# A change to a kernel

A Trainium2 kernel in raw Bass. Each change is traced through the code before it is run; then its result is given, and at the end why.

## The inputs

From the reference program:

~~~python
D_MODEL = 1024
BATCH = 1
SEQ = 512
DEPTH = 1
N_GROUPS = 4
GROUP_WIDTH = D_MODEL // N_GROUPS
HEAD_DIM = 64
GROUP_HEADS = GROUP_WIDTH // HEAD_DIM
CONV_CH = GROUP_WIDTH
CONV_WIDTH = 3
NSA_HEADS = GROUP_HEADS
CMP_LEN = 32
CMP_STRIDE = 16
SLC_LEN = 64
N_SLC = 16
WINDOW = 512
CMP_HIDDEN = GROUP_WIDTH
MLA_HEADS = GROUP_HEADS
Q_LORA = 3 * GROUP_WIDTH // 4
KV_LORA = GROUP_WIDTH // 2
NOPE_DIM = HEAD_DIM
ROPE_DIM = HEAD_DIM // 2
V_DIM = HEAD_DIM
ROPE_THETA = 10000.0
SB_HEADS = GROUP_HEADS
N_BUCKETS = 32
MAX_DISTANCE = 128
D_FF = 4 * D_MODEL
Q_BLOCK = 128
EPS = 1e-6
A_SIZES = [CONV_CH] * 3
NSA_SIZES = [NSA_HEADS * HEAD_DIM] + [HEAD_DIM] * 6 + [3 * NSA_HEADS]
MLA_SIZES = [Q_LORA, KV_LORA, ROPE_DIM]
SB_SIZES = [SB_HEADS * HEAD_DIM] * 3
IN_SIZES = A_SIZES + NSA_SIZES + MLA_SIZES + SB_SIZES
IN_COLS = sum(IN_SIZES)
f32 = jnp.float32
MEM_LEN = 256
HG_HEADS = 4
HG_KEY_DIM = 128
HG_VAL_DIM = 128
HG_KW = HG_HEADS * HG_KEY_DIM
HG_CHUNK = 64
def setup_inputs(seed=0):
    out = dict(first_inputs(seed))
    for name, value in second_inputs(seed + 1).items():
        if name != "x":
            out[name + "_2"] = value
    return out
def setup_inputs(seed=0):
    import zlib
    import numpy as np
    out = dict(_drawn_inputs(seed))
    spreads = {}
    factors = {'conv_b': 6.658,
     'nsa_q_norm': 8.0,
     'nsa_k_norm': 8.0,
     'mla_q_a_norm': 7.111,
     'mla_kv_norm': 5.164,
     'mla_q_norm': 7.855,
     'mla_k_norm': 7.165,
     'out_norm_w': 3.592,
     'norm2_w': 3.543,
     'norm_mix_2': 8.0,
     'lower_bounds_2': 8.0,
     'hg_norm_2': 8.0,
     'attn_sink_2': 8.0,
     'norm_mem_2': 8.0,
     'norm_mem_kv_2': 8.0,
     'norm_ffn_2': 20.468,
     'conv_b_2': 56.433,
     'final_norm_2': 8.039}
    for name, (base, spread) in spreads.items():
        noise = np.random.default_rng([zlib.crc32(name.encode()), seed]).standard_normal(out[name].shape)
        drawn = base * np.exp(spread * noise) if base else spread * noise
        out[name] = __import__('jax').numpy.asarray(drawn.astype(out[name].dtype))
    for name, factor in factors.items():
        out[name] = (out[name] * factor).astype(out[name].dtype)
    return out
~~~

## The kernel

This version passes the check below. Parts that the changes do not touch are left out, as marked.

~~~python
import math
from contextlib import ExitStack
import numpy as np
import concourse.bass as bass
from concourse import mybir
ALU = mybir.AluOpType
ACT = mybir.ActivationFunctionType
AX_X = mybir.AxisListType.X
F32 = mybir.dt.float32
F32R = mybir.dt.float32r
I32 = mybir.dt.int32
U32 = mybir.dt.uint32
P = 128
S = 512
D = 1024
TT = S // P
KT = D // P
# ... lines 18 to 32 left out
def make_consts():
    parts = {}
    eye = np.eye(P, dtype=np.float32)
    parts["ident"] = eye
    parts["ones"] = np.ones((P, P), np.float32)
    parts["blk64"] = np.kron(np.eye(2), np.ones((64, 64))).astype(np.float32)
    row, col = np.arange(P)[:, None], np.arange(P)[None, :]
    parts["suffix"] = (row >= col).astype(np.float32)
    parts["strict"] = (row < col).astype(np.float32)
    parts["neg_strict"] = np.where(row < col, 0, MASKED).astype(np.float32)
    j = np.arange(S)[None, :]
    parts["causal"] = np.where(j <= row + (S - P), 0, MASKED).astype(np.float32)
# ... lines 45 to 48 left out
    parts["turn96"] = turn[:, :96]
# ... lines 50 to 54 left out
    parts["cos96"], parts["sin96"] = cos96, sin96
    j = np.arange(3 * P)[None, :] - P
    parts["band"] = np.where(np.abs(j - row) <= P, 0, MASKED).astype(np.float32)
# ... lines 58 to 65 left out
    parts["turn16"] = turn
    parts["rate"] = rate
    for n in range(5):
        w = 1 << n
        same = (row // (2 * w)) == (col // (2 * w))
        parts[f"lv{n}"] = (same & ((row // w) != (col // w))).astype(np.float32)
    t = np.arange(S)[None, :] + 0 * row
    parts["carryf"] = (t % P != 0).astype(np.float32)
    parts["carryb"] = (t % P != P - 1).astype(np.float32)
    at, where = 0, {}
    for name, a in parts.items():
# ... lines 77 to 85 left out
    return np.ascontiguousarray(np.concatenate(list(parts.values()), 1)), where, hot
# ... lines 87 to 92 left out
def two_blocks(nc, A, out):
    consts, where, _ = make_consts()
    ctx = ExitStack()
    with ctx:
# ... lines 97 to 158 left out
        bank = [ctx.enter_context(nc.psum_tensor(f"bank{i}", [P, S], F32)) for i in range(8)]
# ... lines 160 to 221 left out
        exp_out = sem("exp_out")
        prob_out = sem("prob_out")
        trans_mm = sem("trans_mm")
        trans_act = sem("trans_act")
        trans_dve = sem("trans_dve")
        pv_mm = sem("pv_mm")
# ... lines 228 to 248 left out
        def load(name, *parts):
            load_at[name] = len(loads)
            loads.append(parts)
# ... lines 252 to 263 left out
        load("mem", (D, 0, cut(A["mem_2"][0], 0, 256, 0, D)))
# ... lines 265 to 329 left out
        def use_banks(*banks):
            turn_of["banks"], turn_of["next"] = banks, 0
        def plan(name, who, load_name=None, ends=False, in_bank=None):
            if in_bank is None:
                in_bank = turn_of["banks"][turn_of["next"] % len(turn_of["banks"])]
                turn_of["next"] += 1
            bank_at[name] = in_bank
            tile_before[name] = tile_in.get(in_bank)
            tile_in[in_bank] = name
            tile_at[name] = len(tiles)
            tiles.append((name, who))
            if ends:
                released[load_at[load_name]] = ("tile", len(tiles))
# ... lines 343 to 353 left out
        plan("cq0", "dve", in_bank=4)
        plan_bias(0, "strip")
        plan("cq1", "dve", in_bank=5)
# ... lines 357 to 381 left out
        for i in range(4):
            plan(f"m{i}", "act", "mem", i == 3)
# ... lines 384 to 388 left out
        plan("hid0", "dve", in_bank=6)
# ... lines 390 to 393 left out
        plan("hid1", "dve", in_bank=6)
        plan("s_k1", "dve")
        plan("vc", "dve", in_bank=2)
        plan("s_v0", "dve", in_bank=4)
        plan("svt0", "dve", in_bank=2)
        plan("s_v1", "dve", in_bank=4)
        plan("svt1", "dve", in_bank=2)
# ... lines 401 to 403 left out
        use_banks(2, 4)
        for m in range(8):
            plan(f"memk{m}", "act", f"mkv{m // 2}", m % 2 == 1)
        use_banks(4, 6)
        for i in range(4):
            plan(f"memv{i}", "dve", f"mkv{4 + i}", True)
        use_banks(0, 1, 2, 3)
# ... lines 411 to 416 left out
        def plan_down(name):
            for m in range(KT):
                plan(f"{name}{m}", "dve", in_bank=m if m >= 4 else None)
# ... lines 420 to 426 left out
        split("cq0", "m_q", 0)
        split("cq1", "m_q", P, 108)
        split("ckv", "m_kv", 0)
        split("nv", "m_kv", P)
        split("kcvc", "n_k", 0)
        split("kskw", "n_k", P)
        for t in ("n_q", "a_c", "a_u", "a_b", "s_q", "s_k", "s_v"):
            for i in range(2):
                split(f"{t}{i}", t, P * i)
        for m in range(8):
            split(f"wo{m}", f"out{m // 2}", (m % 2) * P)
        for m in range(32):
            split(f"up{m}", f"up{m // 2}", (m % 2) * P)
        split_rows("wd", "down", 32, "dn")
        for h in range(4):
            plan(f"qa{h}", "dve", f"p{10 + h // 2}", h % 2 == 1)
        plan("ka", "dve")
        plan("va", "dve", "p12", True)
        use_banks(0, 1)
        for h in range(4):
            plan(f"qr{h}", "dve", f"p{h // 2}", h % 2 == 1)
            if h == 0:
                plan("vat", "dve", in_bank=2)
        for g in range(8):
            plan(f"z{g}", "act", f"p{2 + g // 2}", g % 2 == 1)
        for h in range(4):
            plan(f"v{h}", "act", f"p{6 + h // 2}", h % 2 == 1)
            plan(f"vt{h}", "dve", in_bank=bank_at[f"v{h}"])
        for h in range(4):
            plan(f"g{h}", "dve", f"p{8 + h // 2}", h % 2 == 1)
        use_banks(4, 5)
        for m in range(8):
            plan(f"ga{m}", "act", f"ga{m // 2}", m % 2 == 1)
            plan(f"gr{m}", "act", f"gr{m // 2}", m % 2 == 1)
            plan(f"att{m}", "dve", f"ba{m // 2}", m % 2 == 1, in_bank=7)
        use_banks(0, 1, 2, 3)
        for m in range(8):
            plan(f"rec{m}", "dve", f"br{m // 4}", m % 4 == 3)
# ... lines 465 to 473 stand in the diff
            plan(f"u2_{2 * i}", "dve")
            plan(f"u2_{2 * i + 1}", "dve", f"u2_{i}", True)
        plan_down("d2n")
        for h in range(4):
            split(f"qa{h}", f"p{10 + h // 2}", (h % 2) * P)
        split("ka", "p12", 0)
        split("va", "p12", P)
        for n, first in (("qr", 0), ("z", 2), ("v", 6), ("g", 8)):
            for h in range(8 if n == "z" else 4):
                split(f"{n}{h}", f"p{first + h // 2}", (h % 2) * P)
        for m in range(8):
            for n in ("ga", "gr"):
                split(f"{n}{m}", f"{n}{m // 2}", (m % 2) * P)
        for n, load_name in (("mx", "mix"), ("memq", "mem_q"), ("memo", "mem_o")):
            for m in range(8):
                split(f"{n}{m}", f"{load_name}{m // 2}", (m % 2) * P)
        for i in range(11):
            for n in ("g2_", "u2_"):
                for j in range(2):
                    split(f"{n}{2 * i + j}", f"{n}{i}", j * P)
        split_rows("we", "d2_", 22, "d2n")
        def count(who, n):
            return sum(w == who for _, w in tiles[:n])
        def taken(eng, name):
            n = tile_at[name]
            who = tiles[n][1]
            eng.wait_ge(taken_act if who == "act" else taken_dve, count(who, n + 1))
        def open_tile(eng, name):
            if tile_before[name]:
                taken(eng, tile_before[name])
            return bank[bank_at[name]]
        def filled(eng, name):
            eng.wait_ge(tile_filled, tile_at[name] + 1)
            return bank[bank_at[name]]
        def wait_released(eng, i):
            kind, value = released[i]
            eng.wait_ge({"tile": tile_filled, "split": w_split, "cmp": cmp_read}[kind], value)
        def raw_part(name):
# ... lines 512 to 526 left out
        def round_weights(eng, upto):
            while next_part["act"] <= w_part_at[upto]:
# ... lines 529 to 531 left out
                if name not in LAST_PARTS and pair_at[name] >= PAIRS:
# ... lines 533 to 535 left out
                    else:
                        filled(eng, last)
# ... lines 538 to 540 left out
        def ahead(eng, name):
            i = min(w_part_at[name] + PAIRS, *(w_part_at[e] for e in PHASE_ENDS if w_part_at[e] >= w_part_at[name]))\
                if name not in PHASE_ENDS else w_part_at[name]
            round_weights(eng, part_names[i])
# ... lines 545 to 677 left out
        add_big("mem", xt, nt, "nmem")
# ... lines 679 to 694 left out
        def fin_sums(eng, src, first=False, last=False):
# ... lines 696 to 702 left out
        def fin_turn(eng, half, t, ks):
# ... lines 704 to 708 left out
            for k in ks:
                eng.wait_ge(fin_gained, 4 * half + k + 1)
                ins = nc.tensor.transpose(b[:, k * P:(k + 1) * P], ar(8 + 4 * half + k)[:, t * P:(t + 1) * P], ident)
            if KT // 2 - 1 in ks:
# ... lines 713 to 781 left out
        def gained_high(eng, name, k, last_tile=None):
# ... lines 783 to 793 left out
        def nt_free(eng, name, k):
            if k == KT - 1:
                filled(eng, name)
# ... lines 797 to 822 left out
            eng.wait_ge(part_high, split_src_at[name] + 1)
            nc.vector.tensor_tensor(low, src, high.bitcast(F32), ALU.subtract).then_inc(part_out, 1)
        def in_parts(eng, name):
            eng.wait_ge(part_out, split_src_at[name] + 1)
        def round_hidden(eng, name, parts, n, before, up, ready=None, then=None):
            for k in range(n):
                if k >= 8:
                    eng.wait_ge(hidden_used, before + k - 7)
                else:
                    nt_free(eng, f"{up}{n - 1}", k)
                if ready:
                    eng.wait_ge(ready, k + 1)
                else:
                    taken(eng, f"{up}{k}")
                part_round(eng, f"{name}{k}")
                if k == 3 and then:
                    then()
                if k >= 3:
                    round_weights(eng, f"{parts}{k - 1}")
            round_weights(eng, f"{parts}{n - 1}")
        units = []
        for hp in range(2):
            for h in (2 * hp, 2 * hp + 1):
                for qt in range(TT):
                    for kind in ("cmp", "slc", "win"):
                        units.append((kind, h, qt))
        N_NSA = len(units)
        for h in range(4):
            for qt in range(TT):
                units.append(("mla", h, qt))
        N_B1 = len(units)
        for h in range(8):
            for qt in range(TT):
                units.append(("gqa", h, qt))
        N_GQA = len(units)
        for h in range(4):
            for qt in range(TT):
                units.append(("mem", h, qt))
# ... lines 861 to 876 stand in the diff
            return GQA_TILES[n // 2] if n >= 0 and n % 2 == 0 and n // 2 < len(GQA_TILES) else None
        def key_tiles(u):
            kind, h, qt = units[u]
            if kind == "gqa":
                return list(range(max(0, qt - 1), min(TT - 1, qt + 1) + 1))
            if kind == "mem":
                return [0, 1]
            if kind == "cmp":
                return [0]
            return list(range(qt + 1))
        def width(u):
            return N_CMP if units[u][0] == "cmp" else P * len(key_tiles(u))
        def head_rows(h):
            return slice(64 * (h % 2), 64 * (h % 2) + 64)
        def pv_last(u):
            kind, h, qt = units[u]
            return kind not in ("cmp", "slc") and h % 2 == 1 and qt == TT - 1
        def out_group(u):
            kind, h, qt = units[u]
            return {"cmp": 0, "slc": 0, "win": 0, "mla": 2, "gqa": 6, "mem": 10}[kind] + (
                2 * h if kind == "mem" else h // 2)
        def scores(eng, u):
            kind, h, qt = units[u]
            if kind == "gqa":
                eng.wait_ge(score_sh, u - 1)
# ... lines 902 to 908 stand in the diff
            w, qs = width(u), slice(qt * P, (qt + 1) * P)
            if kind in ("cmp", "slc", "win"):
                keys = {"cmp": kc, "slc": ar(KS2), "win": ar(KW2)}[kind][:, 0:w]
                last = nc.tensor.matmul(b[:, 0:w], query(h)[:, qs], keys, start=True, stop=True)
            elif kind == "mla":
                last = nc.tensor.matmul(b[:, 0:w], ar(MQ + h)[0:96, qs], ar(MK + h)[0:96, 0:w], start=True, stop=True)
            elif kind == "gqa":
                k0 = key_tiles(u)[0] * P
                last = nc.tensor.matmul(b[:, 0:w], ar(QA + h // 2)[:, qs], KA[2 * (h // 4) + h % 2][:, k0:k0 + w],
                                        start=True, stop=True)
            else:
                for i in range(2):
                    last = nc.tensor.matmul(b[:, 0:w], ar(MEMQ + 2 * h + i)[:, qs], mem_k[:, 2 * h + i, :],
                                            start=i == 0, stop=i == 1)
            last.then_inc(score_mm, 1)
        SCALE = {"cmp": 64 ** -0.5, "slc": 64 ** -0.5, "win": 64 ** -0.5, "mla": 96 ** -0.5, "gqa": 64 ** -0.5,
                 "mem": 256 ** -0.5}
        def prob_buffer(u):
            return (tile(prob, 0), tile(prob, 1), tile(sq, 2), tile(sq, 3))[u % 4]
        def prob_of(u):
            return prob_buffer(u)[:, 0:width(u)]
        def shift(eng, u):
            kind, h, qt = units[u]
            scale, w = SCALE[kind], width(u)
            b = score_bank(u)
            nm = nmax[:, u % 4:u % 4 + 1]
            eng.wait_ge(score_mm, u + 1)
            if u >= 4:
                eng.wait_ge(trans_mm, u - 3)
            if kind in ("cmp", "mem"):
                link(eng, "dve", nc.vector.tensor_reduce(nm, b[:, 0:w], AX_X, ALU.max))
                nc.vector.tensor_scalar(nm, nm, -scale, NO_KEY, ALU.mult, ALU.min).then_inc(score_sh, 1)
                return
            if kind in ("slc", "win"):
                add = strips[:, h * S + (TT - 1 - qt) * P:(h + 1) * S]
            elif kind == "mla":
                add = const("causal")[:, (TT - 1 - qt) * P:S]
            else:
                k0 = (key_tiles(u)[0] - qt + 1) * P
# ... lines 948 to 953 left out
        def exps(eng, u):
            kind, h, qt = units[u]
# ... lines 956 to 958 left out
            if kind in ("cmp", "mem"):
                nc.scalar.activation(prob_of(u), b[:, 0:width(u)], ACT.Exp, bias=nm, scale=SCALE[kind],
                                     accum_out=total).then_inc(exp_out, 1)
# ... lines 962 to 964 left out
            nc.scalar.activation(prob_of(u), prob_of(u), ACT.Exp, bias=nm, scale=-1.0,
                                 accum_out=total).then_inc(exp_out, 1)
        def normalise(eng, u):
            kind, h, qt = units[u]
            total, inv = rsum[:, u % 4:u % 4 + 1], rinv[:, u % 4:u % 4 + 1]
            eng.wait_ge(exp_out, u + 1)
# ... lines 971 to 975 left out
            if kind in ("cmp", "slc", "win"):
                g = 12 * qt + 3 * h + ("cmp", "slc", "win").index(kind)
# ... lines 978 to 1002 left out
        def values(eng, u):
            kind, h, qt = units[u]
            copied(eng, u)
            g = out_group(u)
            if kind == "mem":
                if qt == 0:
                    eng.wait_ge(head_out, g)
                for m in range(2):
                    for i in range(2):
                        last = nc.tensor.matmul(
                            bank[OUT_BANK[m]][:, qt * P:(qt + 1) * P], mem_v[:, i, (2 * h + m) * P:(2 * h + m + 1) * P],
# ... lines 1014 to 1016 left out
            if qt == 0 and h % 2 == 0 and kind in ("cmp", "mla", "gqa") and g >= 2:
                eng.wait_ge(head_out, g - 1)
            o = bank[OUT_BANK[g % 2]][:, qt * P:(qt + 1) * P]
            odd = h % 2
            first = qt == 0 and not odd and kind not in ("slc", "win")
# ... lines 1022 to 1034 left out
        def take_heads(eng, u, dst):
            eng.wait_ge(pv_mm, u + 1)
            g = out_group(u)
            if units[u][0] == "mem":
# ... lines 1039 to 1042 left out
        def attend_pe(eng, u0, u1, ahead_by=3, between=None):
            for u in range(u0, min(u0 + ahead_by, u1)):
                scores(eng, u)
            for u in range(u0, u1):
                if u + ahead_by < u1:
                    scores(eng, u + ahead_by)
                turn(eng, u)
                if u > u0:
                    values(eng, u - 1)
                if between:
                    between(eng, u)
            values(eng, u1 - 1)
        def attend_act(eng, u0, u1, pair_end, between=None):
            for u in range(u0, u1):
                exps(eng, u)
                if u > u0:
                    if (u - 1) % 2 == 0:
                        copy_turned(eng, u - 1)
                    if u - 2 >= u0:
                        pair_end(eng, u - 2)
                if between:
                    between(eng, u)
            if (u1 - 1) % 2 == 0:
                copy_turned(eng, u1 - 1)
            for u in range(max(u0, u1 - 2), u1):
                pair_end(eng, u)
        def attend_dve_early(eng, u0, u1, between=None):
# ... lines 1070 to 1072 left out
            for u in range(u0, u1):
# ... lines 1074 to 1079 left out
                if between:
                    between(eng, u)
        def attend_dve(eng, u0, u1, between=None):
            shift(eng, u0)
            shift(eng, u0 + 1)
            for u in range(u0, u1):
# ... lines 1086 to 1090 left out
                if between:
                    between(eng, u)
            if (u1 - 1) % 2:
                copy_turned(eng, u1 - 1)
        def pair_end_b1(eng, u):
            kind, h, qt = units[u]
            if kind in ("win", "mla") and h % 2 == 1 and qt == TT - 1:
# ... lines 1098 to 1112 left out
        def stick_sums(eng, h, between):
            eng.wait_ge(sb_sp, 4 * h + 4)
            for kt in range(TT):
# ... lines 1116 to 1125 left out
                between(eng, kt)
# ... lines 1127 to 1540 left out
        def _(eng):
# ... lines 1542 to 1594 left out
            filled(eng, "dn7")
# ... lines 1596 to 1603 left out
            for h in range(4):
                diagonal_keys(eng, h)
                for n in range(LEVELS):
                    level_sub(eng, h, n)
                    if (h, n) == (0, 1):
                        eng.wait_ge(pv_mm, N_GQA)
# ... lines 1610 to 1616 left out
            big_sum(eng, "mem")
            big_sum(eng, "ffn2")
        @block.tensor
        def _(eng):
# ... lines 1621 to 1633 left out
            def features(name, rows=P, big=None, parts=None, ks=range(KT)):
                if 0 in ks:
                    open_tile(eng, name)
                    eng.wait_ge(w_split, w_part_at[name] + 1)
                b = bank[bank_at[name]]
                high, low = part(w_high, name), part(w_low, name)
                for k in ks:
                    if big:
                        big_ready(eng, big, k)
                    if parts:
                        in_parts(eng, f"{parts}{k}")
                    if name == "qr0":
                        eng.wait_ge(mix_low, k + 1)
                    a_high, a_low = nt(k)
                    passes = ((high, a_high), (high, a_low), (low, a_high))
                    for n, (w, a) in enumerate(passes):
                        last = nc.tensor.matmul(b[0:rows, :], w[:, k, 0:rows], a, start=k == 0 and n == 0,
                                                stop=k == KT - 1 and n == 2)
                    if name in LAST_TILES and k < KT - 1:
                        last.then_inc(nt_read, 1)
                if KT - 1 in ks:
                    last.then_inc(tile_filled, 1)
# ... lines 1656 to 1671 left out
            def down(name, hidden_name, parts, n, between=None):
                banks = [open_tile(eng, f"{name}{m}") if m < 4 else bank[m] for m in range(KT)]
                def step(k, m):
                    (a_high, a_low), w = nt(k % 8), [part(x, f"{parts}{k}")[:, m, :] for x in (w_high, w_low)]
# ... lines 1676 to 1679 left out
                for k in range(n):
                    in_parts(eng, f"{hidden_name}{k}")
                    eng.wait_ge(w_split, w_part_at[f"{parts}{k}"] + 1)
# ... lines 1683 to 1686 left out
                for m in range(KT):
                    step(n - 2, m)
                    step(n - 1, m).then_inc(tile_filled, 1)
                    if between:
                        between(m)
# ... lines 1692 to 1735 left out
            def turn_memory():
                slot_ready(eng, "mem")
                mem_tok = slot("mem").rearrange("p (t d) -> p t d", d=D)
# ... lines 1739 to 1744 left out
            def features_and_compress(name, kv, half):
# ... lines 1746 to 1751 left out
                for k in range(KT):
                    features(name, ks=(k,))
# ... lines 1754 to 1761 left out
            features("cq0", big="in1", ks=(0, 1))
# ... lines 1763 to 1766 left out
            features("cq0", big="in1", ks=(2, 3))
            square_sum(eng, 4)
            features("cq1", 108, ks=range(4))
            square_sum(eng, 5)
            features("cq0", big="in1", ks=range(4, 8))
# ... lines 1772 to 1774 left out
            features("cq1", 108, ks=range(4, 8))
# ... lines 1776 to 1781 left out
            features("ckv")
# ... lines 1783 to 1790 left out
            features("nv")
            bias_tables(1, "fwd")
            norm_sums(eng, "ckv")
            features("kcvc")
            bias_tables(2, "strip")
            turn_tokens(eng, "nvt", "nv", ar(MK))
            features("kskw")
# ... lines 1798 to 1800 left out
            features("n_q0")
# ... lines 1802 to 1805 left out
            features("n_q1")
# ... lines 1807 to 1811 left out
            features("a_c0")
# ... lines 1813 to 1816 left out
            features("a_c1")
# ... lines 1818 to 1820 left out
            features("a_u0")
            turn_query(2)
            norm_sums(eng, "mk1")
            features("a_u1")
# ... lines 1825 to 1833 left out
            features("s_q0")
# ... lines 1835 to 1847 left out
            features("s_k1")
# ... lines 1849 to 1882 left out
            def mem_key_pair(eng, u):
                if u < 8:
                    features(f"s_v{u // 4}", ks=range(2 * (u % 4), 2 * (u % 4) + 2))
# ... lines 1886 to 1894 left out
            attend_pe(eng, 0, N_B1, ahead_by=2, between=mem_key_pair)
# ... lines 1896 to 1911 left out
            features("wo0", parts="y", ks=range(6))
            norm_sums(eng, "y3")
            features("wo1", parts="y", ks=range(6))
            for m in range(2):
                features(f"wo{m}", parts="y", ks=(6, 7))
            for m in range(2, 8):
                features(f"wo{m}")
            for m in range(32):
                features(f"up{m}", big="ffn1" if m == 0 else None)
# ... lines 1921 to 1923 left out
            for h in range(4):
                features(f"qa{h}", big="mix" if h == 0 else None)
                if h == 0:
                    big_total(eng, "mix")
            features("ka")
            features("va")
            eng.wait_ge(const2_in, 16)
            for i in range(5):
                features(f"qr{i}" if i < 4 else "z0")
# ... lines 1933 to 1941 left out
            def half_tile(eng, u):
# ... lines 1943 to 1951 left out
                for late in range(2):
                    name = gqa_tile(u, late)
                    if name:
                        features(name, ks=range(4 * late, 4 * late + 4))
            attend_pe(eng, N_B1, N_GQA, ahead_by=2, between=half_tile)
# ... lines 1957 to 1964 left out
                                       start=k == 0, stop=k == 3)
                if k == 3:
                    ins.then_inc(tile_filled, 1)
            for h in range(4):
                for i in range(8):
                    level_scores(eng, h, i)
                    if i in (3, 5):
                        rec_turn_keys(eng, 2 * h + i // 5)
                    if i in (4, 6):
                        rec_updates(eng, 2 * h + i // 6)
                    m = 2 * h + i // 4
                    features(f"{('ga', 'gr')[i // 2 % 2]}{m}", ks=range(4 * (i % 2), 4 * (i % 2) + 4))
                    att_branch(m, i % 4)
                    if i == 0 and h:
                        rec_values(eng, h - 1)
                    if i == 3 and h:
                        rec_total(eng, h - 1)
            rec_values(eng, 3)
            def rec_branch(m, k):
                if k == 0:
                    slot_ready(eng, f"br{m // 4}")
                    open_tile(eng, f"rec{m}")
                eng.wait_ge(rec_gated, k + 1)
                at = 512 * k + (m % 4) * P
                ins = nc.tensor.matmul(bank[bank_at[f"rec{m}"]][:, :], slot(f"br{m // 4}")[:, at:at + P], ar(QH + k),
                                       start=k == 0, stop=k == 3)
                if k == 3:
                    ins.then_inc(tile_filled, 1)
            for m in range(4):
                for k in range(3):
                    rec_branch(m, k)
                if m == 0:
                    rec_total(eng, 3)
            for m in range(4):
                rec_branch(m, 3)
            for m in range(4, 8):
                for k in range(4):
# ... lines 2002 to 2017 stand in the diff
                        features(f"{n}{2 * i + j}", big="ffn2" if (i, n, j) == (0, "g2_", 0) else None)
                        if (i, n, j) == (0, "g2_", 0):
                            big_total(eng, "ffn2")
            def first_half(m):
                if m == 6:
                    for t in range(TT):
                        fin_turn(eng, 0, t, range(4))
            down("d2n", "e", "we", 22, first_half)
            eng.wait_ge(fin_sq, 7)
            fin_sums(eng, tile(sq, 2), first=True)
            for t in range(3):
                fin_turn(eng, 1, t, range(3))
            eng.wait_ge(fin_add, 6)
            fin_sums(eng, acc)
            eng.wait_ge(fin_sq, 8)
            fin_sums(eng, tile(sq, 3), last=True)
            for t in range(3):
                fin_turn(eng, 1, t, (3,))
            fin_turn(eng, 1, 3, range(4))
        @block.scalar
        def _(eng):
            nc.scalar.preload_act_table_set("natural_log_exp_and_others")
            def take(name, dst, rows=P, w=S, func=ACT.Copy, scale=1.0, bias=0.0):
                b = filled(eng, name)
                nc.scalar.activation(dst, b[0:rows, 0:w], func, scale=scale, bias=bias).then_inc(taken_act, 1)
            for k in range(2):
                taken(eng, f"x{k}")
                big_square(eng, "in1", k)
            round_weights(eng, "cq0")
            eng.wait_ge(cols_out, 1)
            for k in range(4):
                taken(eng, f"x{k}")
                gained_high(eng, "in1", k)
                if k == 1:
                    round_weights(eng, "cq1")
            for k in range(2, 4):
                big_square(eng, "in1", k)
# ... lines 2055 to 2059 left out
            ahead(eng, "cq0")
            ahead(eng, "cq1")
            taken(eng, "cq1")
            norm_squares(eng, "cq")
            ahead(eng, "ckv")
# ... lines 2065 to 2068 left out
            ahead(eng, "nv")
            norm_factor(eng, "ckv")
            ahead(eng, "kcvc")
            ahead(eng, "kskw")
# ... lines 2073 to 2076 left out
            ahead(eng, "n_q0")
# ... lines 2078 to 2082 left out
            ahead(eng, "n_q1")
# ... lines 2084 to 2088 left out
            ahead(eng, "a_c0")
# ... lines 2090 to 2092 left out
            ahead(eng, "a_c1")
# ... lines 2094 to 2101 left out
            ahead(eng, "a_u0")
            norm_squares(eng, "mk2")
            norm_factor(eng, "mk1")
            ahead(eng, "a_u1")
# ... lines 2106 to 2110 left out
            ahead(eng, "a_b0")
# ... lines 2112 to 2114 left out
            def hidden_exp(kv):
                b = filled(eng, f"hid{kv}")
# ... lines 2117 to 2120 left out
            ahead(eng, "a_b1")
# ... lines 2122 to 2124 left out
            ahead(eng, "s_q0")
            norm_squares(eng, "mq2")
            norm_factor(eng, "mq1")
            ahead(eng, "s_q1")
# ... lines 2129 to 2133 left out
            ahead(eng, "s_k0")
# ... lines 2135 to 2140 left out
            ahead(eng, "s_k1")
# ... lines 2142 to 2147 left out
            attend_act(eng, 0, N_B1, pair_end_b1, take_mem_k)
# ... lines 2149 to 2170 left out
            filled(eng, "memv3")
# ... lines 2172 to 2177 left out
            def big_norm(name, tile_name, parts=None, keep_ahead=False, then=None):
                for k in range(KT):
                    if keep_ahead:
                        ahead(eng, f"{tile_name}{k}")
                    if k == 6 and parts:
                        round_weights(eng, parts)
# ... lines 2184 to 2188 left out
            def big_norm_behind(name, tile_name, first):
                for k in range(KT - 1):
                    ahead(eng, f"{tile_name}{k}")
# ... lines 2192 to 2195 left out
                ahead(eng, f"{tile_name}7")
# ... lines 2197 to 2199 left out
                filled(eng, first)
                ahead(eng, first)
                big_factor(eng, name)
            big_norm_behind("ffn1", "wo", "up0")
            def square_up(m):
                filled(eng, f"up{m}")
                ahead(eng, f"up{m}")
# ... lines 2207 to 2230 left out
            filled(eng, "dn7")
# ... lines 2232 to 2236 left out
            filled(eng, "qa0")
            ahead(eng, "qa0")
            big_factor(eng, "mix")
            for h in range(1, 4):
                ahead(eng, f"qa{h}")
            ahead(eng, "ka")
            for k in range(KT):
                mix_high_again(eng, k)
            ahead(eng, "va")
            def sigmoid_of(name, dst, done):
                b = filled(eng, name)
# ... lines 2248 to 2250 left out
                ahead(eng, name)
# ... lines 2252 to 2254 left out
            def out_of_tile(eng, u):
# ... lines 2256 to 2261 left out
                elif name[0] == "v":
# ... lines 2263 to 2265 left out
                    ahead(eng, name)
                else:
                    sigmoid_of(name, ar(GR + i), g_exp)
            def pair_end_gqa(eng, u):
                _, h, qt = units[u]
                if h % 2 == 1 and qt == TT - 1:
                    take_heads(eng, u, ar(QA + h // 2))
            def tile_and_first_levels(eng, u):
                out_of_tile(eng, u)
                if u in (N_GQA - 7, N_GQA - 6):
                    rec_log(eng, u - N_GQA + 7)
                if u == N_GQA - 3:
                    level_exps(eng, 0, 0)
            attend_act(eng, N_B1, N_GQA, pair_end_gqa, tile_and_first_levels)
            def gate_tile(name, dst, n):
# ... lines 2281 to 2284 left out
                ahead(eng, name)
# ... lines 2286 to 2291 left out
                    eng.wait_ge(ends_out, 2 * ((m + 1) // 2))
                gate_tile(f"gr{m}", gate_at(m), 2 * m + 1)
            for h in range(4):
                for n in range(LEVELS):
                    if h or n:
                        level_exps(eng, h, n)
                    if n == 0 and h:
                        gate_rec(2 * h - 1)
                    if n == 1:
                        if h:
                            rec_take(h - 1)
                        rec_end_exp(eng, 2 * h)
                    if n == 2:
                        gate_tile(f"ga{2 * h}", merge_at(2 * h), 4 * h)
                        if h:
                            rec_square(eng, h - 1)
                        if h + 1 < 4:
                            rec_log(eng, 2 * h + 2)
                            rec_log(eng, 2 * h + 3)
                    if n == 3:
                        rec_copy_keys(eng, 2 * h)
                        rec_end_exp(eng, 2 * h + 1)
                    if n == 4:
                        if h:
                            rec_factor(eng, h - 1)
                        gate_rec(2 * h)
                    if n == 5:
                        rec_copy_keys(eng, 2 * h + 1)
                    if n == 6:
                        gate_tile(f"ga{2 * h + 1}", merge_at(2 * h + 1), 4 * h + 2)
                block_keep(eng, h, 6)
                block_keep(eng, h, 7)
            gate_rec(7)
            rec_take(3)
            rec_square(eng, 3)
            round_weights(eng, "mx1")
            rec_factor(eng, 3)
            for k in range(8):
# ... lines 2330 to 2338 stand in the diff
                    take_heads(eng, u, [ar(2 * h), ar(2 * h + 1)])
# ... lines 2340 to 2346 stand in the diff
            for m in range(22):
                filled(eng, f"g2_{m}")
                ahead(eng, f"g2_{m}")
                if m % 2:
                    for i in (m - 1, m):
                        eng.wait_ge(conv2_out, i + 1)
                        if i >= 2:
                            taken(eng, f"u2_{i - 2}")
                        nc.scalar.activation(conv_e[i % 2], conv_c[i % 2], ACT.Silu).then_inc(conv2_silu, 1)
                    for i in (m - 1, m):
                        if i < 21:
                            ahead(eng, f"u2_{i}")
            nc.scalar.preload_act_table_set("natural_log_exp_and_others")
            round_hidden(eng, "e", "we", 22, 30, "u2_", None, lambda: ahead(eng, "u2_21"))
            for k in range(KT):
                fin_square(eng, k)
            fin_factor(eng)
            eng.wait_ge(fin_rb, 1)
            for t in range(TT):
                eng.wait_ge(fin_mm, t + 1)
                nc.scalar.activation(ar(2 * t), bank[bank_at[FIN_BANK[0, t]]][:, :], ACT.Copy,
                                     scale=token_rb[:, t:t + 1]).then_inc(fin_act, 1)
        @block.vector
        def _(eng):
            nc.vector.memset(eps_col, EPS)
            nc.vector.memset(rel_rep[32:33], MASKED)
            nc.vector.memset(one_col, 1.0)
            nc.vector.memset(ar(24)[:, 0:2 * P], 0.0).then_inc(cols_zero, 1)
            def take(name, dst, rows=P, w=S):
                b = filled(eng, name)
                nc.vector.tensor_copy(dst, b[0:rows, 0:w]).then_inc(taken_dve, 1)
            for k in range(4):
                take(f"x{k}", xt(k))
            eng.wait_ge(cols_turned, 1)
            nc.vector.tensor_copy(col_sb[:, 0:KT], bank[7][:, 0:KT]).then_inc(cols_out, 1)
            eng.wait_ge(cols_out, 1)
            split_on_dve(eng, 0)
            next_part["dve"] = w_part_at["wo0"]
# ... lines 2385 to 2401 left out
            def take_normed(name, dst, rows=P):
                b = filled(eng, name)
                nc.vector.tensor_tensor(dst, b[0:rows, :], in_rb[0:rows, :], ALU.mult).then_inc(taken_dve, 1)
            def take_query(name, dst):
                b = filled(eng, name)
                nc.vector.scalar_tensor_tensor(dst, b[:, :], 0.125, in_rb[:, :], ALU.mult, ALU.mult).then_inc(taken_dve, 1)
            def take_raw_pairs():
                b = filled(eng, "kcvc")
# ... lines 2410 to 2429 left out
            def gated_conv(i):
                b = filled(eng, f"a_u{i}")
# ... lines 2432 to 2443 left out
            def conv_gate(i):
                b = filled(eng, f"a_b{i}")
# ... lines 2446 to 2456 left out
            def hidden_silu(kv):
                b = filled(eng, f"hid{kv}")
# ... lines 2459 to 2504 left out
            for i in range(2):
                b = filled(eng, f"mv{i}")
# ... lines 2507 to 2528 left out
            take_query("s_q0", ar(SQT))
            norm_apply(eng, "mq1")
            take_query("s_q1", ar(SQT + 1))
# ... lines 2532 to 2543 left out
            def normalise_memory(eng, u):
                if u in (4, 8):
                    take_normed(f"s_v{u // 4 - 1}", sv_raw[u // 4 - 1])
                if u - 1 in STICK_TURN_AT:
                    i = STICK_TURN_AT.index(u - 1)
                    b = filled(eng, f"svt{i}")
# ... lines 2550 to 2576 left out
            def add_to_residual(name, k):
                b = filled(eng, name)
# ... lines 2579 to 2628 left out
            def relu_of(m):
                b = filled(eng, f"up{m}")
# ... lines 2631 to 2662 left out
            for i in range(5):
                name, dst = (f"qa{i}", ar(QA + i)) if i < 4 else ("ka", ar(K_RAW))
                b = filled(eng, name)
# ... lines 2666 to 2675 left out
            def silu_of(h, name, dst, exp_done):
                b = filled(eng, f"{name}{h}")
# ... lines 2678 to 2681 left out
            b = filled(eng, "va")
# ... lines 2683 to 2700 left out
            for i in range(4):
                rope_of(i)
                silu_of(i, "qr", QH, qr_exp)
                if i == 0:
                    b = filled(eng, "vat")
# ... lines 2706 to 2710 left out
            def rest_of_tile(eng, u):
# ... lines 2712 to 2720 left out
                elif name:
                    h = int(name[1:])
                    b = filled(eng, f"vt{h}")
# ... lines 2724 to 2727 left out
                if u == N_GQA - 9:
                    eng.wait_ge(f_out, 5)
                if u in (N_GQA - 9, N_GQA - 8):
                    rec_floor(eng, u - N_GQA + 9)
                if u in (N_GQA - 6, N_GQA - 5):
                    rec_scan(eng, u - N_GQA + 6)
                if u == N_GQA - 1:
                    level_mul(eng, 0, 0)
            attend_dve_early(eng, N_B1, N_GQA, rest_of_tile)
            eng.wait_ge(f_out, 8)
            def att_gate(m):
                b = filled(eng, f"att{m}")
# ... lines 2740 to 2745 left out
                    if n < DVE_LEVELS:
                        level_keep(eng, h, n)
                    if n == 0 and h:
                        att_gate(2 * h - 1)
                    if n == 1:
                        split_on_dve(eng, w_part_at[f"gr{2 * h}"])
                        rec_end_mul(eng, 2 * h)
                    if n == 2 and h + 1 < 4:
                        rec_floor(eng, 2 * h + 2)
                        rec_floor(eng, 2 * h + 3)
                    if n == 3:
                        split_on_dve(eng, w_part_at[f"ga{2 * h + 1}"])
                    if n == 4:
                        rec_end_mul(eng, 2 * h + 1)
                        att_gate(2 * h)
                        rec_states(eng, 2 * h)
                    if n == 5:
                        split_on_dve(eng, w_part_at[f"gr{2 * h + 1}"])
                        if h + 1 < 4:
                            rec_scan(eng, 2 * h + 2)
                            rec_scan(eng, 2 * h + 3)
                        if h:
                            rec_gate(eng, h - 1)
                    if n == 6:
                        rec_states(eng, 2 * h + 1)
                        if h + 1 < 4:
                            split_on_dve(eng, w_part_at[f"ga{2 * h + 2}"])
            att_gate(7)
            split_on_dve(eng, w_part_at["mx1"])
            rec_gate(eng, 3)
            for m in range(8):
                b = filled(eng, f"rec{m}")
                eng.wait_ge(gate_sig, 2 * m + 2)
                dve.tensor_tensor(gate_at(m), b[:, :], gate_at(m), ALU.mult).then_inc(taken_dve, 1)
                taken(eng, f"rec{m}")
                dve.tensor_tensor(merge_at(m), merge_at(m), gate_at(m), ALU.add).then_inc(merged, 1)
                if m:
# ... lines 2783 to 2794 stand in the diff
                        part_rest(eng, f"o{2 * h - 2 + i}")
            attend_dve(eng, N_GQA, N_ALL, rests_of_head)
            part_rest(eng, "o6")
            part_rest(eng, "o7")
            add_and_split("ffn2", "memo")
            for p in padded:
                dve.memset(p[:, 0:1], 0.0)
                last = dve.memset(p[:, S + 1:S + 2], 0.0)
            last.then_inc(pads, 1)
            def conv2(m):
                g, c = padded[m % 2], conv_c[m % 2]
                b = filled(eng, f"g2_{m}")
                eng.wait_ge(big_rb, big_at["ffn2"] + 1)
                if m >= 2:
                    eng.wait_ge(conv2_out, m - 1)
                dve.tensor_tensor(g[:, 1:S + 1], b[:, :], rb[:, 0:S], ALU.mult).then_inc(taken_dve, 1)
                taken(eng, f"g2_{m}")
                w = [col("cw2", 22 * j + m) for j in range(3)]
                link(eng, "dve", dve.tensor_scalar(c, g[:, 0:S], w[0], col("cb2", m), ALU.mult, ALU.add))
                link(eng, "dve", dve.scalar_tensor_tensor(c, g[:, 1:S + 1], w[1], c, ALU.mult, ALU.add))
                dve.scalar_tensor_tensor(c, g[:, 2:S + 2], w[2], c, ALU.mult, ALU.add).then_inc(conv2_out, 1)
            for i in range(11):
                for m in (2 * i, 2 * i + 1):
                    conv2(m)
                    low_ahead(eng, f"g2_{m}")
                for m in (2 * i, 2 * i + 1):
                    x = conv_e[m % 2]
                    eng.wait_ge(conv2_silu, m + 1)
                    link(eng, "dve", dve.tensor_tensor(x, x, rb[:, 0:S], ALU.mult))
                    if m == 21:
                        for k in range(4):
                            part_rest(eng, f"e{k}")
                    b = filled(eng, f"u2_{m}")
                    dve.tensor_tensor(ar(m), x, b[:, :], ALU.mult).then_inc(taken_dve, 1)
                    low_ahead(eng, f"u2_{m}")
            for k in range(4, 22):
                split_on_dve(eng, w_part_at[f"we{k - 2}"])
# ... lines 2832 to 2862 left out
~~~

## The check

Each version is built for the chip and then run in the instruction-level simulator with its race detector on. The run must end, and the outputs must be finite and agree with the reference within bounds. A version can fail by a data race, a semaphore race, a deadlock, NaN or inf, wrong values, a read of memory that it has not written, or a refusal by the build. The simulator fills memory that was never written with NaN and refuses most reads of bytes that still belong to an earlier tile.

## Change 1, to the kernel above

~~~diff
--- before.py
+++ after.py
@@ -465,9 +465,10 @@
         for m in range(8):
             plan(f"mx{m}", "dve")
         for m in range(8):
-            plan(f"memq{m}", "dve", f"mem_q{m // 2}", m % 2 == 1)
+            plan(f"memq{m}", "dve", f"mem_q{m // 2}", m % 2 == 1, in_bank=4 if m == 7 else None)
+        use_banks(0, 1, 2, 3)
         for m in range(8):
-            plan(f"memo{m}", "dve")
+            plan(f"memo{m}", "dve", in_bank=4 if m == 0 else None)
         for i in range(11):
             plan(f"g2_{2 * i}", "dve")
             plan(f"g2_{2 * i + 1}", "dve", f"g2_{i}", True)
@@ -861,16 +862,25 @@
         N_ALL = len(units)
         B1_SCORE_BANK = (0, 1)
         GQA_SCORE_BANK = (2, 3)
-        MEM_SCORE_BANK = (0, 1, 2, 4)
+        MEM_SCORE_BANK = (0, 1, 2)
         TRANS_BANK = (3, 6)
         GQA_TRANS_BANK = (4, 6)
         OUT_BANK = (5, 7)
         def score_bank(u):
             if units[u][0] == "mem":
-                return bank[MEM_SCORE_BANK[u % 4]]
+                return bank[MEM_SCORE_BANK[u % 3]]
             return bank[(GQA_SCORE_BANK if units[u][0] == "gqa" else B1_SCORE_BANK)[u % 2]]
         def trans_bank(u):
             return bank[(GQA_TRANS_BANK if units[u][0] == "gqa" else TRANS_BANK)[u % 2]]
+        MEM_FILL = 3
+        def mem_fill(u):
+            n = u - N_GQA - MEM_FILL
+            if 0 <= n < 4:
+                return "memq7", (2 * n, 2 * n + 1)
+            n = u - N_GQA - 11
+            if 0 <= n < 4:
+                return "memo0", (n,)
+            return None
         GQA_TILES = [*(f"z{g}" for g in range(1, 8)), *(f"v{i}" for i in range(4)), *(f"g{h}" for h in range(4))]
         def gqa_tile(u, late):
             n = u - N_B1 - late
@@ -902,7 +912,9 @@
                 if qt == 0 and h % 2 == 0:
                     eng.wait_ge(rope2, 2 + h // 2)
             elif kind == "mem":
-                eng.wait_ge(exp_out, u - 3)
+                eng.wait_ge(exp_out, u - 2)
+                if h == 3 and qt == 0:
+                    taken(eng, "memq7")
             elif u >= 2:
                 eng.wait_ge(exp_out, u - 1)
             b = score_bank(u)
@@ -2002,16 +2014,21 @@
                     rec_branch(m, k)
             for m in range(8):
                 features(f"mx{m}", parts="g" if m == 0 else None)
-            for m in range(8):
+            for m in range(7):
                 features(f"memq{m}", big="mem" if m == 0 else None)
                 if m == 0:
                     big_total(eng, "mem")
-            taken(eng, "memq7")
+            taken(eng, "memq6")
             eng.wait_ge(mem_back, 32)
-            attend_pe(eng, N_GQA, N_ALL)
+            def fill_unit(eng, u):
+                if mem_fill(u):
+                    name, ks = mem_fill(u)
+                    features(name, parts="o" if name == "memo0" else None, ks=ks)
+            attend_pe(eng, N_GQA, N_ALL, ahead_by=2, between=fill_unit)
             eng.wait_ge(head_out, 18)
-            for m in range(8):
-                features(f"memo{m}", parts="o" if m == 0 else None)
+            features("memo0", parts="o", ks=range(4, 8))
+            for m in range(1, 8):
+                features(f"memo{m}")
             for i in range(11):
                 for n in ("g2_", "u2_"):
                     for j in range(2):
@@ -2330,9 +2347,13 @@
                 eng.wait_ge(merged, k + 1)
                 part_round(eng, f"g{k}")
             big_norm_behind("mem", "mx", "memq0")
-            for m in range(8):
+            for m in range(7):
                 filled(eng, f"memq{m}")
                 ahead(eng, f"memq{m}")
+            def round_after_fill(eng, u):
+                if u == N_GQA + MEM_FILL + 5:
+                    filled(eng, "memq7")
+                    ahead(eng, "memq7")
             def pair_end_mem(eng, u):
                 _, h, qt = units[u]
                 if qt == TT - 1:
@@ -2340,7 +2361,7 @@
                     eng.wait_ge(head_out, 12 + 2 * h)
                     for i in range(2):
                         part_round(eng, f"o{2 * h + i}")
-            attend_act(eng, N_GQA, N_ALL, pair_end_mem)
+            attend_act(eng, N_GQA, N_ALL, pair_end_mem, round_after_fill)
             big_norm_behind("ffn2", "memo", "g2_0")
             nc.scalar.preload_act_table_set("silu_and_others")
             eng.wait_ge(pads, 1)
@@ -2783,12 +2804,16 @@
                     part_rest(eng, f"g{m - 1}")
             part_rest(eng, "g7")
             add_and_split("mem", "mx")
-            for m in range(8):
+            def take_query(m):
                 b = filled(eng, f"memq{m}")
                 eng.wait_ge(big_rb, big_at["mem"] + 1)
                 dve.tensor_tensor(ar(MEMQ + m), b[:, :], rb[:, 0:S], ALU.mult).then_inc(taken_dve, 1)
                 low_ahead(eng, f"memq{m}")
+            for m in range(7):
+                take_query(m)
             def rests_of_head(eng, u):
+                if u == N_GQA + MEM_FILL + 4:
+                    take_query(7)
                 _, h, qt = units[u]
                 if h and qt == TT - 2:
                     for i in range(2):
~~~

### Trace

1. Hunks in diff order.
   - Plan: `memq7` and `memo0` go to bank 4; `use_banks(0, 1, 2, 3)` restarts the rotation before `memo`.
   - Scores: `MEM_SCORE_BANK` shrinks to (0, 1, 2), indexed `u % 3`; `mem_fill` is new.
   - `scores`: waits `exp_out >= u - 2`, and head 3 adds `taken(eng, "memq7")`.
   - Tensor: seven `memq` tiles come first, with `taken` on `memq6`; `memq7` and half of `memo0` run between units, and `ahead_by` becomes 2.
   - Scalar: `filled` and `ahead` of `memq7` move to unit N_GQA+8.
   - Vector: `take_query(m)` is new, and the take of `memq7` moves to unit N_GQA+7.

2. Numbers. N_NSA = 48, N_B1 = 64, N_GQA = 96, N_ALL = 112. Relative units r = 0..15. `memq7` fills k = (0,1), (2,3), (4,5), (6,7) at r = 3, 4, 5, 6. `memo0` fills k = 0, 1, 2, 3 at r = 11, 12, 13, 14, and k = 4..7 after the attention.

3. Does one three-bank score slot get overwritten too early? Score u shares its bank with u-3. The wait `exp_out >= u - 2` means units 0..u-3 are exponentiated: score 99 waits for 97, so exps of 96 is over. The vector maximum of the same bank comes before the exp through `score_sh`. The last, 111, waits for 109, which covers unit 108. The modulus matches the wait.

4. Are banks 0 to 3 free when attention starts? `memq0..3` take 0..3 and `memq4..6` take 0..2, given that rec and mx consume 16 turns. `taken(eng, "memq6")` counts every vector take through `memq6`, so all are drained. TRANS_BANK 3 is also covered.

5. Is bank 4 exclusive? Mem scores no longer name it; transposes use 3 and 6, outputs 5 and 7. `memq7` opens after the last gate tile of bank 4 is taken. `memo0` opens with `taken("memq7")`, so the write at r=11 follows the vector read at r=7. The accumulation group is alone in the bank: `start` only at k=0, `stop` at k=7. The Trainium skill's PSUM page says a first matmul clears bits only in its own bank and quadrants, so score matmuls in between leave the partial sum intact.

6. Tile counts. Filling order is memq0..6, memq7, memo0, memo1, equal to the plan order, so `tile_filled` means the same tile. Vector takes also run in that order. Partial `features` calls increment only when `KT - 1 in ks`.

7. Does the output split overwrite `nt` before `memq7` reads it? `pair_end_mem` rounds o0, o1 after unit r=3, and `take_heads` waits `pv_mm` for that unit. `values(3)` is issued in iteration 4, after the fill of iteration 3 that reads k = 0, 1. The TensorE page states that matmuls complete in program order, so that increment covers the reads. Head 1 rounds o2, o3 after values(7), while k = 2, 3 were read at r=4. o4 and o6 come later than r=6. The vector low halves follow `part_high`. No overwrite is early.

8. Are the parts ready for `memo0`? `rests_of_head` produces o0, o1 at r=6, o2, o3 at r=10, o4, o5 at r=14, then o6, o7. The fill at r=14 needs o3, and k = 4..7 comes after the attention. `in_parts` waits each one.

9. Is the last query read before it exists? Head 3 reads MEMQ+6 and MEMQ+7. Its first score, r=12, is issued in iteration 10 and waits for the take of `memq7`; later scores follow on the same queue. `rb` still belongs to "mem", because ffn2's factor comes after `memo`.

10. Can the new waits form a cycle? Vector at r=7 waits for `memq7`, complete at tensor r=6. That tensor point needs turn(6) and values(5), served by vector work up to iteration 6 as the loop shape suggests. `low_ahead("memq7")` may wait for scalar rounding at r=8. Scalar r=8 needs the shift of unit 8; `attend_dve` shifts two units up front, so the loop should shift u+2, placing it in iteration 6. Scalar then waits only for `memq7`. Tensor r=10 waits for vector r=7. No edge returns. Parts of `attend_dve` are left out.

11. Does `ahead_by=2` starve `attend_dve`? Shift of u+2 needs score u+2, issued at the head of tensor iteration u, before `turn(u)`. It waits only for exps of u-1.

12. Weights of `memq7`: `ahead("memq6")` and the low split for `memq6` both come before attention, so `w_split` reaches it before r=3. Weights of `memo0` at r=11: `ahead("memq6")` before attention rounds onward to them unless `PHASE_ENDS` holds `memq7`. That list is left out. Explicit restarts appear for `mx1` but none for `memo`, which suggests that this boundary is not an end. If it were one, r=11 would hang.

13. `mem_back >= 32` is waited before attention, while `memq7` now completes afterwards. The lines issuing those transfers are left out; nothing printed ties them to `memq7`.

14. Later banks: memo1..7 take 0,1,2,3,0,1,2, so g2_0 takes 3 and, 44 tiles on, d2n0..3 take 3,0,1,2. `down` obtains these through `open_tile`, and the final block uses `bank_at[FIN_BANK[0, t]]`, so names carry the shift. d2n4 writes bank 4 well after `memo0` is taken.

15. `take_query` rebinds an earlier two-argument function. Its visible uses, such as `take_query("s_q0", ar(SQT))`, run before the rebinding. The new one-argument calls all follow it.

16. Weighing. The riskiest new access is the o0/o1 split over `nt` that `memq7` still reads; `take_heads` waiting on `pv_mm` closes it. What remains is a possible hang over `memo0`'s weights or the hidden transfer waits, neither supported by printed lines. The expectation is that the version completes with correct values.

Verdict before the run: it passes the check (chance of passing: 80 in 100).

### Result

The version passed the check.

## Why change 1 passed

A near version failed with a data race:

~~~text
PsumBankConflict: PSUM bank conflict (core 0): PE WRITE(bank3) and the earlier Activation READ(bank3) both use PSUM bank 3, partitions 0-31, and nothing orders them: the earlier instruction is Activation instruction #900 and engine PE is only synchronized with Activation instructions through #899.
Prior Instruction I-11108 : ACT Activation wait:S[pv_mm]>=95 out=[dt.float32@prob_t_set:[[1024, 128], [1, 256]]] in=[dt.float32@bank3_set:[[512, 128], [1, 256]], 0, 1, 0] func=ActivationFunctionType.Copy  update:S[trans_act]++1
[cut]
~~~

From that version to this one:

~~~diff
--- before.py
+++ after.py
@@ -466,8 +466,8 @@
             plan(f"mx{m}", "dve")
         for m in range(8):
-            plan(f"memq{m}", "dve", f"mem_q{m // 2}", m % 2 == 1, in_bank=6 if m == 7 else None)
-        use_banks(1, 2, 3, 0)
+            plan(f"memq{m}", "dve", f"mem_q{m // 2}", m % 2 == 1, in_bank=4 if m == 7 else None)
+        use_banks(0, 1, 2, 3)
         for m in range(8):
-            plan(f"memo{m}", "dve", in_bank=6 if m == 0 else None)
+            plan(f"memo{m}", "dve", in_bank=4 if m == 0 else None)
         for i in range(11):
             plan(f"g2_{2 * i}", "dve")
@@ -863,5 +863,5 @@
         B1_SCORE_BANK = (0, 1)
         GQA_SCORE_BANK = (2, 3)
-        MEM_SCORE_BANK = (0, 1, 2, 4)
+        MEM_SCORE_BANK = (0, 1, 2)
         TRANS_BANK = (3, 6)
         GQA_TRANS_BANK = (4, 6)
@@ -869,9 +869,7 @@
         def score_bank(u):
             if units[u][0] == "mem":
-                return bank[MEM_SCORE_BANK[u % 4]]
+                return bank[MEM_SCORE_BANK[u % 3]]
             return bank[(GQA_SCORE_BANK if units[u][0] == "gqa" else B1_SCORE_BANK)[u % 2]]
         def trans_bank(u):
-            if units[u][0] == "mem":
-                return bank[3][:, 256 * (u % 2):256 * (u % 2) + 256]
             return bank[(GQA_TRANS_BANK if units[u][0] == "gqa" else TRANS_BANK)[u % 2]]
         MEM_FILL = 3
@@ -915,5 +913,5 @@
                     eng.wait_ge(rope2, 2 + h // 2)
             elif kind == "mem":
-                eng.wait_ge(exp_out, u - 3)
+                eng.wait_ge(exp_out, u - 2)
                 if h == 3 and qt == 0:
                     taken(eng, "memq7")
@@ -2027,5 +2025,5 @@
                     name, ks = mem_fill(u)
                     features(name, parts="o" if name == "memo0" else None, ks=ks)
-            attend_pe(eng, N_GQA, N_ALL, between=fill_unit)
+            attend_pe(eng, N_GQA, N_ALL, ahead_by=2, between=fill_unit)
             eng.wait_ge(head_out, 18)
             features("memo0", parts="o", ks=range(4, 8))
~~~

The tightest resource is PSUM. The two fill tiles need a bank of their own for the attention, while transposes of one unit overlap the copy-out of the previous one. Here transposes keep `TRANS_BANK = (3, 6)` indexed by `u % 2`. Even units use bank 3, copied by the scalar engine; odd units use bank 6. The PE can therefore write unit u while unit u-1 is still read.

The near version put `memq7` and `memo0` in bank 6, and squeezed both transposes into halves of bank 3 with `bank[3][:, 256 * (u % 2):256 * (u % 2) + 256]`. The message shows a scalar Copy out of bank 3 into `prob_t_set`, updating `trans_act`, unordered with a PE write to bank 3. Likely these are unit 96's copy and unit 97's transposes; the message does not name the units. Separate columns do not help: the PSUM page and the message both count a bank by partitions.

This version moves the fill tiles to bank 4, and `MEM_SCORE_BANK = (0, 1, 2)` gives bank 4 up. Banks 0-2 hold scores, 3 and 6 transposes, 5 and 7 outputs, 4 the fill. `taken(eng, "memq7")` inside `open_tile` orders `memo0` after the drain of bank 4.

On a chip. No chip run of this version is shown, and a pass in the simulator leaves that open.

The trace in hindsight. Step 5 decided it: bank 4 has no second user, since "transposes use 3 and 6, outputs 5 and 7". No step followed transposes of unit u against the copy of u-1, the access that broke nearby, and step 16 ranked the `nt` split first instead. Step 11 is false in "It waits only for exps of u-1": the score of relative unit 12, issued in iteration 10, also executes `taken(eng, "memq7")`, as step 9 says. Steps 10, 12 and 13 rested on left-out lines: the `attend_dve` body, `PHASE_ENDS` and the `mem_back` transfers. The pass settles in the simulator that none of them hangs this version.

To carry over. When a change gives a tile its own PSUM bank during a pipelined phase, list every bank user of that phase. Check that a PE write and another engine's read of neighbouring units never share a bank on the same partitions with nothing that orders them, since disjoint columns do not separate them.
